# A change to a kernel

A Trainium2 kernel in raw Bass. Each change is traced through the code before it is run; then its result is given, and at the end why.

## The inputs

From the reference program:

~~~python
D_MODEL = 1024
BATCH = 1
SEQ = 256
DEPTH = 2
DEC_BATCH = 8
DEC_SEQ = 1
PAST_LEN = 2048
PAGE_SIZE = 128
N_MIXERS = 2
N_RWKV = (DEPTH + 1) // 2
N_MLA = DEPTH // 2
RW_HEAD = 64
RW_HEADS = D_MODEL // RW_HEAD
RW_DECAY_LORA = 64
RW_AAA_LORA = 64
RW_MV_LORA = 32
RW_GATE_LORA = 128
RW_GN_EPS = 64e-5
MLA_HEADS = 16
MLA_Q_LORA = 384
MLA_KV_LORA = 256
MLA_NOPE = 64
MLA_ROPE = 32
MLA_V = 64
MLA_SCALE = (MLA_NOPE + MLA_ROPE) ** -0.5
ROPE_THETA = 10000.0
Q_BLOCK = 128
PEER_HEADS = 8
PEER_N_KEYS = 128
PEER_N_EXPERTS = PEER_N_KEYS * PEER_N_KEYS
PEER_TOPK = 16
PEER_D_KEY = 256
PEER_BLOCK = 128
NORM_EPS = 1e-6
kernel_name = 'rwkv7_mla_peer_hybrid_step'
F32 = jnp.float32
~~~

The reference program's inputs, by name, type and shape:

~~~text
x_prompt: float32 [1, 256, 1024]
x_sample: float32 [8, 1, 1024]
cache_ckv: float32 [1, 160, 128, 256]
cache_kpe: float32 [1, 160, 128, 32]
page_table: int32 [8, 16]
state_wkv: float32 [1, 8, 16, 64, 64]
state_shift: float32 [1, 8, 1024]
norm_mix: float32 [2, 1024]
norm_ffn: float32 [2, 1024]
rw_mu: float32 [1, 6, 1024]
rw_w_in: float32 [1, 3, 1024, 1024]
rw_w0: float32 [1, 1024]
rw_w1: float32 [1, 1024, 64]
rw_w2: float32 [1, 64, 1024]
rw_a0: float32 [1, 1024]
rw_a1: float32 [1, 1024, 64]
rw_a2: float32 [1, 64, 1024]
rw_v0: float32 [0, 1024]
rw_v1: float32 [0, 1024, 32]
rw_v2: float32 [0, 32, 1024]
rw_g1: float32 [1, 1024, 128]
rw_g2: float32 [1, 128, 1024]
rw_k_k: float32 [1, 1024]
rw_k_a: float32 [1, 1024]
rw_r_k: float32 [1, 16, 64]
rw_ln_w: float32 [1, 1024]
rw_ln_b: float32 [1, 1024]
rw_w_out: float32 [1, 1024, 1024]
mla_w_in: float32 [1, 1024, 672]
mla_q_norm: float32 [1, 384]
mla_kv_norm: float32 [1, 256]
mla_w_qb: float32 [1, 384, 1536]
mla_w_kvb: float32 [1, 256, 2048]
mla_qn_nope: float32 [1, 64]
mla_qn_rope: float32 [1, 32]
mla_kn_nope: float32 [1, 64]
mla_kn_rope: float32 [1, 32]
mla_w_out: float32 [1, 1024, 1024]
peer_w_q: float32 [2, 1024, 2048]
peer_sub_keys: float32 [2, 2, 128, 128]
peer_u: float32 [2, 16384, 1024]
peer_v: float32 [2, 16384, 1024]
~~~

## The kernel

This version passes the check below. Parts that the changes do not touch are left out, as marked.

~~~python
from contextlib import ExitStack
import numpy as np
import concourse.bass as bass
from concourse import mybir
F32 = mybir.dt.float32
F32R = mybir.dt.float32r
F16 = mybir.dt.float16
I32 = mybir.dt.int32
U32 = mybir.dt.uint32
ALU = mybir.AluOpType
ACT = mybir.ActivationFunctionType
AX = mybir.AxisListType
P = 128
D = 1024
DC = D // P
NP_ = 256
NS = 8
T = NP_ + NS
HEADS = 16
CH = 64
NCH = NP_ // CH
QL, KVL, ROPE = 384, 256, 32
QC = QL // P
SCALE = (64 + 32) ** -0.5
EPS = 1e-6
GN_EPS = 64e-5
NPAGE = 16
PAGES = NS * NPAGE
POOL = (5 * PAGES + 3) // 4
NSLOT = 16
POOL_SLOTS = range(1, NSLOT - 1, 2)
PH = 8
TOPK = 16
SR = PH * NS
TT = [(0, 128), (128, 128), (256, 8)]
NEG = -1e30
VERY_NEG = -3e38
RING = 5
TILES = {}
_n = 0
FRONT = [("r", 8), ("k", 8), ("v", 8), ("w1", 1), ("a1", 1), ("g1", 1), ("w2", 1), ("a2", 1), ("g2", 1)]
STORED = {name: sum(n for _, n in FRONT[:i]) for i, (name, _) in enumerate(FRONT)}
FRONT = FRONT[1:2] + FRONT[3:] + FRONT[0:1] + FRONT[2:3]
STREAM_AT = [STORED[name] + i for name, n in FRONT for i in range(n)]
for _name, _count in FRONT + [("rw_out", 8), ("wq0", 16), ("peer0", 256),
                      ("mla_in", 6), ("qb", 12), ("mla_out", 8), ("wq1", 16), ("peer1", 256)]:
    TILES[_name] = _n
    _n += _count
NTILES = _n
GR = 2
HALF = P // 2
OHT = 4
GATE_UNIT = 2.0 ** 14
OHS = 2
NSETS = T // OHT
PACE = 1680
WHI = 3
GROUP_S, GROUP_U = 6, 7
NGROUP = NSETS // GROUP_S
LEAD_U = P - NGROUP * GROUP_U
TURN_AT = 46
EXP_AT = 38
def tiles_before(i):
    return LEAD_U + i // GROUP_S * GROUP_U + i % GROUP_S
def sets_before(n):
    r = n - LEAD_U
    return 0 if r < 0 else r // GROUP_U * GROUP_S + min(r % GROUP_U + 1, GROUP_S)
VECS = ["norm_mix0", "norm_mix1", "norm_ffn0", "norm_ffn1", "mu0", "mu1", "mu2", "mu3", "mu4", "mu5",
        "w0", "a0", "k_k", "k_a", "r_k", "ln_w", "ln_b"]
VCOL = {n: i * DC for i, n in enumerate(VECS)}
for _n2, _w in [("q_norm", 3), ("kv_norm", 2), ("qn_nope", 1), ("qn_rope", 1), ("kn_nope", 1), ("kn_rope", 1)]:
    VCOL[_n2] = max(VCOL.values()) + (DC if len(VCOL) == len(VECS) else _prev)
    _prev = _w
NV = VCOL["kn_rope"] + 1
CONSTS = ["ident", "ones", "iota"]
STAGE = ["bd64", "bd32", "rot", "stack", "half0", "half1", "quar0", "quar1", "quar2", "quar3"]
CCOL = {n: i * P for i, n in enumerate(CONSTS)}
CCOL["tok_of"] = len(CONSTS) * P
CCOL["head_of"] = CCOL["tok_of"] + NS
NCONST = CCOL["head_of"] + PH
SCOL = {n: i * P for i, n in enumerate(STAGE)}
SCOL["amask"] = len(STAGE) * P
SCOL["to_head"] = SCOL["amask"] + 3 * P
SCOL["of_head"] = SCOL["to_head"] + P
NSTAGE = SCOL["of_head"] + D
WMASKS = ["strict", "incl"] + [f"level{i}" for i in range(6)]
def const_arrays():
    i = np.arange(P)
    eye = np.eye(P, dtype=np.float32)
    rot = np.zeros((P, P), np.float32)
    for m in range(P):
        if m % 32 < 16:
            rot[m + 16, m] = -1.0
        else:
            rot[m - 16, m] = 1.0
    causal = np.where(i[None, :] <= i[:, None], 0.0, NEG).astype(np.float32)
# ... lines 97 to 102 left out
    tok_of = i[:, None] % NS == np.arange(NS)[None, :]
    head_of = i[:, None] // NS == np.arange(PH)[None, :]
    cols = [mats[n] for n in CONSTS] + [tok_of, head_of]
    cols += [mats[n] for n in STAGE] + [causal, np.zeros((P, P)), causal]
# ... lines 107 to 121 left out
    def __init__(self, eng):
        self.eng, self.n = eng, {}
    def next(self, sem, k=1):
        v = self.n.get(id(sem), 0) + k
        self.n[id(sem)] = v
        self.eng.wait_ge(sem, v)
    def passed(self, sem, k):
        self.n[id(sem)] = self.n.get(id(sem), 0) + k
    def count(self, sem):
        return self.n.get(id(sem), 0)
def build(nc, x_t, shift_t, vecs, consts, wmasks, rope, wstream, sub_keys, mla_w, page_table, cache_t, cache_n,
          state, y_out, ckv_out, kpe_out, wkv_p_out, shift_out, wkv_s_out):
    ctx = ExitStack()
    with ctx:
        def sb(name, cols, dt=F32):
            return ctx.enter_context(nc.sbuf_tensor(name, [P, cols], dt))
        def sem(name):
            return ctx.enter_context(nc.semaphore(name))
        HID = P * T
        X_AT = HID
        W_AT = X_AT + 2 * DC * T
        OH_AT = W_AT + WHI * D
        oh_words = OHT * 4 * P // 2
        KEY_AT = OH_AT + 2560
        ARENA = KEY_AT + OHT * P // 2 + 5 * T // 2 + 2 * T
        XN_AT = HID - DC * T
        FIXED = XN_AT - 3 * T - 4 * P
        STAGE_AT = ARENA - NSTAGE
        arena = sb("arena", ARENA)
        arena_at = nc.sbuf_base - 4 * ARENA
        assert arena_at % 32 == 0
        ring = sb("ring", RING * D)
        ring_at = nc.sbuf_base - 4 * RING * D
        xbuf = sb("xbuf", DC * T)
        xnbuf = arena[:, XN_AT:HID]
# ... lines 157 to 161 left out
        ps = ctx.enter_context(nc.psum_tensor("ps", [P, 8, 512], F32))
        scr_in = nc.dram_tensor("scr_in", [6, NS, D], F32).ap()
        scr_y = nc.dram_tensor("scr_y", [NS, D], F32).ap()
        xT = xbuf[:, :].rearrange("p (c t) -> p c t", c=DC)
        xn = xnbuf.rearrange("p (c t) -> p c t", c=DC)
        def C(name, n=P):
            if name in SCOL:
                return stage[:, SCOL[name]:SCOL[name] + n]
            return cst[:, CCOL[name]:CCOL[name] + n]
        def V(name, i=0, n=1):
            return vec[:, VCOL[name] + i:VCOL[name] + i + n]
        def vb(name, n=T):
            return V(name, 0, DC).unsqueeze(2).broadcast_to([P, DC, n])
        def slot(n):
            s = n % RING
            return ring[:, s * D:(s + 1) * D].rearrange("p (c m) -> p c m", c=DC)
        top, end = [0], [STAGE_AT]
        def A(cols, *dims):
            if top[0] < HID and top[0] + cols > FIXED:
                top[0] = HID
            a = arena[:, top[0]:top[0] + cols]
            top[0] += cols
            assert top[0] <= end[0], top[0]
            if len(dims) == 2:
                return a.rearrange("p (a b) -> p a b", b=dims[1])
            if len(dims) == 3:
                return a.rearrange("p (a b c) -> p a b c", b=dims[1], c=dims[2])
            return a
# ... lines 190 to 205 left out
        def over(view, n, *dims):
            a = view.rearrange("p c t -> p (c t)")[:, 0:n]
            if len(dims) == 2:
                return a.rearrange("p (a b) -> p a b", b=dims[1])
            if len(dims) == 3:
                return a.rearrange("p (a b c) -> p a b c", b=dims[1], c=dims[2])
            return a
# ... lines 213 to 243 left out
        H = arena[:, 0:HID].rearrange("p (n t) -> p n t", n=P)
        def halves(name, cols, at):
            assert at + cols <= ARENA
            return nc.alloc_sbuf_tensor_at(name, [P, cols], F32R, offset=arena_at + 4 * at)
        x_hi, x_lo = halves("x_hi", DC * T, X_AT), halves("x_lo", DC * T, X_AT + DC * T)
        w_hi = halves("w_hi", WHI * D, W_AT)
        ring_lo = nc.alloc_sbuf_tensor_at("ring_lo", [P, RING * D], F32R, offset=ring_at)
        h_hi, h_lo = halves("h_hi", WHI * T, OH_AT), halves("h_lo", WHI * T, OH_AT + WHI * T)
        x_half = [a[:, :].rearrange("p (c t) -> p c t", c=DC) for a in (x_hi, x_lo)]
        h_half = [a[:, :].rearrange("p (g t) -> p g t", t=T) for a in (h_hi, h_lo)]
        upper_of = lambda e: w_hi[:, e % WHI * D:(e % WHI + 1) * D]
        lower_of = lambda n: ring_lo[:, n % RING * D:(n % RING + 1) * D]
        PASSES = ((0, 0), (0, 1), (1, 0))
# ... lines 257 to 268 left out
        S = A(2 * 16 * P, 2, 16, P)
# ... lines 270 to 334 left out
        NPG = PAGES * HEADS
        SN = A(2 * NPG, PAGES, 2 * HEADS)
        SS = A(NPG, PAGES, HEADS)
# ... lines 338 to 345 left out
        PR = rs8.rearrange("p c t -> p (c t)")[:, 0:NPG].rearrange("p (g h) -> p g h", h=HEADS)
# ... lines 347 to 352 left out
        ptab = ctx.enter_context(nc.sbuf_tensor("ptab", [1, PAGES], I32))
        consts_in = sem("consts_in")
        more_in = sem("more_in")
        slot_in = [sem(f"slot_in{i}") for i in range(RING)]
        tile_used = sem("tile_used")
# ... lines 358 to 416 left out
        hi_ready = sem("hi_ready")
# ... lines 418 to 461 left out
        def page(eng, stream, at, dst, signal):
            phys = eng.value_load(ptab[0:1, bass.ds(at, 1)], min_val=0, max_val=POOL - 1)
            eng.dma_start(dst, stream[bass.ds(phys, 1), :, :].rearrange("o p n -> (o p) n")).then_inc(signal, 16)
        @block.sync
        def _(sp):
# ... lines 467 to 475 left out
            def load(n, at, it=0, step=0):
                if n >= RING:
                    sp.wait_ge(tile_used, it * step + (n + 1 - RING))
                s = n % RING
                src = wstream[at, :, :] if step == 0 else \
                    wstream[bass.ds(it * (2 * step) + at, 1), :, :].rearrange("o p n -> (o p) n")
                sp.dma_start(ring[:, s * D:(s + 1) * D], src).then_inc(slot_in[s], 16)
            def pairs(n, at):
                with sp.Fori(0, 6) as it:
                    for k in range(2 * RING):
                        load(n + k, at + 4 * (k // 2) + k % 2, it, 2 * RING)
                for k in range(12 * RING, 12 * RING + 2):
                    load(n + k, at + 4 * (k // 2) + k % 2)
            def experts(first):
                for half in range(2):
                    n, at = first + HALF * half, first + P * half
                    for k in range(2):
                        load(n + k, at + k)
                    pairs(n + 2, at + 2)
                for half in range(2):
                    n, at = first + P + HALF * half, first + P * half
                    pairs(n, at + 4)
                    for k in range(HALF - 2, HALF):
                        load(n + k, at + P - HALF + k)
# ... lines 500 to 521 left out
            def own(ins):
                steps[0] += 1
                ins.then_inc(st_step, 1)
                pool.wait_ge(st_step, steps[0])
# ... lines 526 to 542 left out
            def state_in(qd):
                pool.dma_start(st_q[qd % 2].rearrange("p v k -> p (v k)"), state[:, qd * D:(qd + 1) * D]).then_inc(st_in[qd % 2], 16)
# ... lines 545 to 592 left out
        def _(pe):
            w = Seen(pe)
            taken = [0] * 8
            def take(b, n=1):
                if taken[b]:
                    pe.wait_ge(bank_free[b], taken[b])
                taken[b] += n
            def tile(n):
                pe.wait_ge(slot_in[n % RING], 16 * (n // RING + 1))
                return slot(n)
            def mm(out, lhsT, rhs, start=True, stop=True, **kw):
                return nc.tensor.matmul(out, lhsT, rhs, start=start, stop=stop, **kw)
            def group_sums(src, n, lhsT):
                for i in range(n):
                    take(i)
                    mm(ps[:, i, 0:T], lhsT, src[:, i, :]).then_inc(for_dve, 1)
            def head_sums(src, b=0):
                take(b)
                for c in range(DC):
                    last = mm(ps[0:HEADS, b, 0:T], C("to_head")[:, c * HEADS:(c + 1) * HEADS], src[:, c, :],
                              c == 0, c == DC - 1)
                last.then_inc(for_dve, 1)
            def head_spread(rs):
                w.next(root_ready)
                for c in range(DC):
                    take(c)
                    mm(ps[:, c, 0:T], C("of_head", D)[0:HEADS, c * P:(c + 1) * P], rs).then_inc(for_dve, 1)
            def head_roots(src, rs):
                head_sums(src)
                head_spread(rs)
            def norm_sum(c):
                w.next(sq_ready)
                mm(ps[:, 4, 0:T], C("ones"), xn[:, c, :], c == 0, c == DC - 1).then_inc(sum_done, 1)
            def row_norm():
                take(4)
                for c in range(DC):
                    norm_sum(c)
            def project_and_norm(first, src):
                take(4)
                for o in range(DC):
                    project(first + o, 1, src, banks=(o % 4,))
                    if o >= 2:
                        norm_sum(o - 2)
                for c in range(DC - 2, DC):
                    norm_sum(c)
            def project(first, n, src, banks=(0, 1, 2, 3), kc=DC, rows=P):
                for o in range(n):
                    b = banks[o % len(banks)]
                    take(b)
                    wt = tile(first + o)
                    for c in range(kc):
                        last = mm(ps[0:rows, b, 0:T], wt[:, c, 0:rows], src[:, c, :], c == 0, c == kc - 1)
                    last.then_inc(tile_used, 1)
            def turn(out, src, rows=P):
                return nc.tensor.transpose(out, src, C("ident")[0:rows, 0:rows])
            def peer(layer):
                first = TILES[f"wq{layer}"]
                if layer == 1:
                    pe.wait_ge(skb_in, 16)
                for g in range(16 + 1):
                    if g < 16:
                        take(g % 2)
                        wt = tile(first + g)
                        for c in range(DC):
                            if g == 0:
                                w.next(xn_part)
                            last = mm(ps[:, g % 2, 0:T], wt[:, c, :], xn[:, c, :], c == 0, c == DC - 1)
                        last.then_inc(tile_used, 1)
                    if g >= 1:
                        w.next(q_copied)
# ... lines 663 to 674 left out
            def choices():
# ... lines 676 to 686 left out
                last.then_inc(for_dve, 1)
            def experts(layer):
                u0 = TILES[f"peer{layer}"]
                lo0, s0, h0 = 2 * P * layer, NSETS * layer, P * layer
                parts = lambda e: (upper_of(e), lower_of(u0 + e))
                pe.wait_ge(xlo_ready, layer + 1)
                marks[layer] = list(taken)
                def hidden(n):
                    b = n % 4
                    take(b)
                    pe.wait_ge(lo_ready, lo0 + n + 1)
                    wt = parts(n)
                    for c in range(DC):
                        for k, (i, j) in enumerate(PASSES):
                            last = mm(ps[:, b, 0:T], wt[i][:, c * P:(c + 1) * P], x_half[j][:, c, :],
                                      c + k == 0, c == DC - 1 and k == 2)
                    last.then_inc(tile_used, 1)
                def gate_set(i):
                    b, st = 4 + i % 4, i % OHS
                    take(b, 2)
                    pe.wait_ge(ohlow_made, s0 + i + 1)
                    pe.wait_ge(oh2g_made, s0 + i + 1)
                    for u in range(OHT):
                        for k in range(2):
                            last = mm(ps[:, b, u * P:(u + 1) * P], oh1[st][:, :, u], oh2g[st][:, k, u, :], k == 0, k == 1)
                    last.then_inc(oh_used, 1)
                def outputs(n, it=0):
# ... lines 714 to 716 left out
                    for c in range(DC):
# ... lines 718 to 723 left out
                        if n == P - 1 and c < DC - 1:
                            last.then_inc(out_made, 1)
                    last.then_inc(tile_used, 1)
                for n in range(TURN_AT):
                    hidden(n)
# ... lines 729 to 749 left out
            for c in range(DC):
                w.next(mix_ready)
                last = mm(ps[:, 0, 0:T], wt[:, c, :], mix[0][:, c, :], c == 0, c == DC - 1)
            last.then_inc(tile_used, 1)
            w.next(xn_ready)
            project(TILES["k"] + 1, 7, mix[0], banks=(1, 2, 3, 0))
# ... lines 756 to 758 left out
            for name, src, rows in [("w2", lw, 64), ("a2", la, 64), ("g2", lg, 128)]:
                w.next(lora_ready)
                wt = tile(TILES[name])
                for o in range(DC):
                    take(o % 4)
                    last = mm(ps[:, o % 4, 0:T], wt[0:rows, o, :], src[0:rows, :])
                    last.then_inc(tile_used if o == DC - 1 else for_act, 1)
            pe.wait_ge(more_in, 16 * 5)
            w.next(stat_ready)
# ... lines 768 to 774 left out
            def sample_rows(js):
                w.next(smp_ready)
                for j in js:
                    for half in range(2):
                        b = 4 + (2 * j + half) % 4
                        take(b)
                        for c in range(4):
                            last = turn(ps[0:NS, b, c * P:(c + 1) * P], smp[:, j, half * 4 + c, :])
                        last.then_inc(for_act, 1)
# ... lines 784 to 838 left out
            def level_z(x, lev):
                w.next(nt_ready[x])
                w.next(x_ready[x])
                take(4 + x)
                for q in range(4):
                    for f in range(2):
                        last = mm(ps[par[f], 4 + x, q * CH:(q + 1) * CH], q4(NTl[x][lev % 2])[par[f], q, :],
                                  q4(Xs[x])[par[f], q, :])
                last.then_inc(for_act, 1)
# ... lines 848 to 861 left out
            def solve(x):
                w.next(xt_ready[x])
                w.next(rhs_ready[x])
                take(x)
                for q in range(4):
                    for f in range(2):
                        last = mm(ps[par[f], x, q * P:(q + 1) * P], q4(XTs[x])[par[f], q, :], q4(RHS[x])[par[f], q, :])
                last.then_inc(for_act, 1)
            def chunk_maps(x):
# ... lines 871 to 874 left out
                BK = BKrow[x].rearrange("p (i j h k) -> p i j h k", i=2, j=2, h=2)
# ... lines 876 to 939 left out
            for c in range(DC):
                w.next(xn_part)
                last = mm(ps[:, 0, 0:T], wt[:, c, :], xn[:, c, :], c == 0, c == DC - 1)
            last.then_inc(tile_used, 1)
            project(TILES["mla_in"] + 1, 5, xn, banks=(1, 2, 3, 0))
            w.next(sq_ready)
# ... lines 946 to 1094 left out
            project_and_norm(TILES["mla_out"], o_t)
            peer(1)
        @block.vector
        def _(dve):
# ... lines 1099 to 1101 left out
            def own(ins):
                steps[0] += 1
                ins.then_inc(dve_step, 1)
                dve.wait_ge(dve_step, steps[0])
            def tell(*sems):
                for s in sems:
                    dve.sem_inc(s, 1)
            def tt(out, a, b, op):
                return v.tensor_tensor(out, a, b, op)
            def root(x):
                v.reciprocal(x, x).then_inc(rsq_in, 1)
                w.next(rsq_out)
            def row_root():
                rs = rsb[:, 0:T]
                w.next(sum_done, DC)
                own(v.tensor_scalar(rs, ps[:, 4, 0:T], 1.0 / D, EPS, ALU.mult, ALU.add))
                tell(bank_free[4])
                root(rs)
            def norm_chunk(gain, c):
                return v.scalar_tensor_tensor(xn[:, c, :], xT[:, c, :], V(gain, c), rsb[:, 0:T], ALU.mult, ALU.mult)
            def mixed(m, mu, c):
                return v.scalar_tensor_tensor(mix[m % 3][:, c, :], xx[:, c, :], V(f"mu{mu}", c), xn[:, c, :],
                                              ALU.mult, ALU.add)
            def row_norm(gain):
                row_root()
                for c in range(DC):
                    norm_chunk(gain, c).then_inc(xn_part, 1)
                w.next(xn_part, DC)
                tell(xn_ready)
            def take_sums(n, op):
                for i in range(n):
                    w.next(for_dve)
                    own(op(i))
                    tell(bank_free[i])
# ... lines 1136 to 1148 left out
            def residual(first):
                for o in range(DC):
                    dve.wait_ge(tile_used, first + o + 1)
                    own(tt(xT[:, o, :], ps[:, o % 4, 0:T], xT[:, o, :], ALU.add))
                    tell(x_added, bank_free[o % 4])
            def top16(rows, pace):
                n = len(rows) * (rows[0][2].shape[1] + 140)
                for vals, places, src, work in rows:
                    last = v.max(vals[:, 0:8], src)
                own(last)
                pace(n)
                for vals, places, src, work in rows:
                    v.max_index(places[:, 0:8], vals[:, 0:8], src)
                    last = v.match_replace(work, vals[:, 0:8], src, VERY_NEG)
                own(last)
                pace(2 * n)
                for vals, places, src, work in rows:
                    last = v.max(vals[:, 8:16], work)
                own(last)
                pace(n)
                for vals, places, src, work in rows:
                    last = v.max_index(places[:, 8:16], vals[:, 8:16], work)
                own(last)
                pace(n)
            def choose_head(h, pace):
                top16([(v16[:, i, 2 * h + k], i16u[:, i, 2 * h + k], S[:, i, 2 * h + k], S2[:, 2 * i + k])
                       for i in range(2) for k in range(2)], pace)
                shape = [P, TOPK, TOPK]
                for i in range(2):
                    last = tt(cand[:, i].rearrange("p (a b) -> p a b", a=TOPK),
                              v16[:, i, 2 * h].unsqueeze(2).broadcast_to(shape),
                              v16[:, i, 2 * h + 1].unsqueeze(1).broadcast_to(shape), ALU.add)
                own(last)
                pace(2 * 400)
                top16([(ts16[:, i, h], posu[:, i, h], cand[:, i], cand2[:, i]) for i in range(2)], pace)
            def choose_samples(pace):
                top16([(v16s[:, k], i16su[:, k], Ss[:, k], Ss2[:, k]) for k in range(2)], pace)
                shape = [SR, TOPK, TOPK]
                own(tt(cands.rearrange("p (a b) -> p a b", a=TOPK), v16s[:, 0].unsqueeze(2).broadcast_to(shape),
                       v16s[:, 1].unsqueeze(1).broadcast_to(shape), ALU.add))
                pace(400)
                top16([(ts16s, posus, cands, cands2)], pace)
            def gates(pace):
                for i in range(2):
                    v.tensor_copy(i16f[:, i], i16u[:, i])
                    best, pos = ts16[:, i], posu[:, i].rearrange("p h k -> p (h k)")
                    own(v.tensor_copy(smax[:, i], best[:, :, 0:1]))
                    tt(best, best, smax[:, i].broadcast_to([P, PH, TOPK]), ALU.subtract).then_inc(gate_in, 1)
                    v.tensor_scalar(abu[:, i, 0, :], pos, 4, None, ALU.logical_shift_right)
                    own(v.tensor_scalar(abu[:, i, 1, :], pos, 15, None, ALU.bitwise_and))
                    own(v.tensor_copy(abf[:, i], abu[:, i]))
                    pace(1200)
                v.tensor_copy(i16sf, i16su)
                own(v.tensor_copy(smaxs, ts16s[:, 0:1]))
# ... lines 1203 to 1205 left out
                own(v.tensor_copy(abfs, abus))
                pace(600)
                def one_hot(i, k):
                    return tt(eqs[k].rearrange("p h (a b) -> p (h a) b", a=TOPK),
                              abf[:, i, k, :].unsqueeze(2).broadcast_to([P, P, TOPK]),
                              C("iota")[:, 0:TOPK].unsqueeze(1).broadcast_to([P, P, TOPK]), ALU.is_equal)
                def keys(i, k):
                    return tt(eq_rows(eqs[k]), eq_rows(eqs[k]), key_of(i, k), ALU.mult)
                def take(i, k):
                    return v.tensor_reduce(sel[:, i, k, :], eqs[k].rearrange("p h (a b) -> p (h a) b", a=TOPK), AX.X,
                                           ALU.add)
                for i in range(2):
                    one_hot(i, 0)
                    pace(2190)
                    own(one_hot(i, 1))
                    pace(2190)
                    keys(i, 0)
                    pace(2190)
                    own(keys(i, 1))
                    pace(2190)
                    take(i, 0)
                    pace(2190)
                    own(take(i, 1))
                    pace(2190)
                    w.next(gate_exp)
                    best, sums = ts16[:, i], smax[:, i]
                    own(v.tensor_reduce(sums.rearrange("p h o -> p (h o)"), best, AX.X, ALU.add))
                    own(v.reciprocal(sums, sums))
                    tt(sel[:, i, 2, :].rearrange("p (h k) -> p h k", h=PH), best,
                       sums.broadcast_to([P, PH, TOPK]), ALU.mult).then_inc(sel_ready, 1)
                    w.next(sel_ready)
                square = [SR, TOPK, TOPK]
# ... lines 1238 to 1246 left out
                w.next(gate_exp)
                own(v.tensor_reduce(smaxs, ts16s, AX.X, ALU.add))
                own(v.reciprocal(smaxs, smaxs))
                own(tt(sels[:, 2], ts16s, smaxs.broadcast_to([SR, TOPK]), ALU.mult))
                wide = [SR, 3, PH, TOPK]
                tt(selx, sels.unsqueeze(2).broadcast_to(wide),
                   C("head_of", PH)[0:SR].unsqueeze(1).unsqueeze(3).broadcast_to(wide), ALU.mult).then_inc(sel_ready, 1)
                w.next(sel_ready)
            def peer(layer):
                row_norm(f"norm_ffn{layer}")
                w.next(xhi_ready)
                tt(x_lo[:, :], xnbuf, x_hi[:, :].bitcast(F32), ALU.subtract).then_inc(xlo_ready, 1)
                v.tensor_copy(keys8, C("iota").unsqueeze(2).broadcast_to([P, P, OHT]))
                u0 = TILES[f"peer{layer}"]
                lo0, s0, h0, p0 = 2 * P * layer, NSETS * layer, P * layer, (P - LEAD_U) * layer
                hid, sets, done = marks[layer], marks["sets", layer], marks["done", layer]
                split, work = [0], [0]
                def lower(e, it=0):
                    dve.wait_ge(hi_ready, it * 15 + (lo0 + e + 1))
                    n = u0 + e
                    tt(lower_of(n), slot(n).rearrange("p c m -> p (c m)"), upper_of(e).bitcast(F32),
                       ALU.subtract).then_inc(lo_ready, 1)
                def no_pace(cols):
                    pass
                def pace(cols):
                    work[0] += cols
                    while work[0] >= PACE:
                        work[0] -= PACE
                        if split[0] < TURN_AT + WHI:
                            lower(split[0])
                            split[0] += 1
                for h in range(PH):
                    w.next(s_copied, 2)
                    if h == PH // 2:
                        pace(WHI * PACE)
                    choose_head(h, pace if h >= PH // 2 else no_pace)
                w.next(s_copied)
                choose_samples(pace)
                gates(pace)
                pace(TURN_AT * PACE)
                for i, (t0_, nt) in enumerate(TT):
                    w.next(for_dve)
                    own(v.tensor_copy(idx[:, :, t0_:t0_ + nt],
                                      ps[:, 4 + i, 0:3 * P].rearrange("p (k n) -> p k n", k=3)[:, :, 0:nt]))
                    tell(bank_free[4 + i])
                v.tensor_copy(idxh[:, 0:2, :], idx[:, 0:2, :])
                own(v.tensor_scalar(rest, idx[:, 2, :], GATE_UNIT, None, ALU.mult))
                own(v.tensor_copy(idxh[:, 2, :], rest))
                tt(low, rest, idxh[:, 2, :], ALU.subtract).then_inc(low_ready, 1)
                def one_hots(i):
                    st = i % OHS
                    these = lambda lo, n: idxh[:, lo:lo + n, i * OHT:(i + 1) * OHT]
                    if i >= OHS:
                        dve.wait_ge(oh_used, s0 + i - OHS + 1)
                    tt(oh1[st], keys8, these(0, 1).broadcast_to([P, P, OHT]), ALU.is_equal)
                    if i >= OHS:
                        dve.wait_ge(ohlow_made, s0 + i - OHS + 1)
                    tt(oh2[st], keys8.rearrange("p n u -> p u n"),
                       idxh[:, 1, i * OHT:(i + 1) * OHT].unsqueeze(2).broadcast_to([P, OHT, P]), ALU.is_equal).then_inc(oh2_made, 1)
                    dve.wait_ge(oh2_made, s0 + i + 1)
                    tt(oh2g[st][:, 0], oh2[st],
                       idxh[:, 2, i * OHT:(i + 1) * OHT].unsqueeze(2).broadcast_to([P, OHT, P]),
                       ALU.mult).then_inc(oh2g_made, 1)
                def hidden_made(n):
                    dve.wait_ge(bank_free[n % 4], hid[n % 4] + n // 4 + 1)
                def gate_all(i):
                    b, d = 4 + i % 4, tiles_before(i)
                    these = H[:, 0:d, i * OHT:(i + 1) * OHT]
                    hidden_made(d - 1)
                    dve.wait_ge(bank_free[b], sets[b] + 2 * (i // 4) + 1)
                    tt(these, ps[:, b, :].rearrange("p (t n) -> p n t", t=OHT)[:, 0:d, :], these, ALU.mult
                       ).then_inc(bank_free[b], 1)
                def gate_part(n):
                    these = H[:, n, 0:OHT * sets_before(n)]
                    hidden_made(n)
                    tt(these, hpart[:, (n - LEAD_U) % 2, 0:OHT * sets_before(n)], these, ALU.mult).then_inc(part_used, 1)
                def hidden_lower(n, it=0):
                    dve.wait_ge(hhi_ready, it * 15 + (h0 + n + 1))
                    of = H[:, n, :] if n < 8 else H[:, bass.ds(it * 15 + n, 1), :].rearrange("p o t -> p (o t)")
                    tt(h_half[1][:, n % WHI, :], of, h_half[0][:, n % WHI, :].bitcast(F32), ALU.subtract
                       ).then_inc(h_ready, 1)
# ... lines 1328 to 1351 left out
                for c in range(DC):
                    b = (4 + c) % 8
                    if c < DC - 1:
                        w.next(out_made)
                    else:
                        dve.wait_ge(tile_used, u0 + 2 * P)
                    own(v.scalar_tensor_tensor(xT[:, c, :], ps[:, b, 0:T], 1.0 / GATE_UNIT, xT[:, c, :], ALU.mult, ALU.add))
                    tell(x_added, bank_free[b])
            def sample_sums(c):
                qd = c // 2
                if c % 2 == 0:
                    w.next(st_kk)
                    v.tensor_reduce(skk, st_tmp, AX.X, ALU.add).then_inc(st_sum, 1)
                else:
                    w.next(st_rr)
                    v.tensor_reduce(y_smp[:, 16 * qd:16 * qd + 16], st_tmp, AX.X, ALU.add).then_inc(st_done, 1)
# ... lines 1368 to 1379 left out
            for m, mu in enumerate([1, 4, 5, 0, 3]):
                if m >= 2:
                    dve.wait_ge(tile_used, users[m - 2])
                for c in range(DC):
                    last = mixed(m + 1, mu, c)
# ... lines 1385 to 1410 left out
            tt(Kb, Kb, kk_t[:, :, 0:NP_], ALU.mult)
            dve.wait_ge(tile_used, TILES["g1"] + 1)
            own(tt(kb, Bb, k_t[:, :, 0:NP_], ALU.mult))
            own(tt(Bb, Bb, a_t[:, :, 0:NP_], ALU.mult))
# ... lines 1415 to 1430 left out
            def mask(m):
                return wm[:, m, :].unsqueeze(1).broadcast_to([P, 4, CH])
            def mask2(m):
                return wm[:, m, :].unsqueeze(1).unsqueeze(1).broadcast_to([P, 2, 2, CH])
# ... lines 1435 to 1451 left out
            def level_x(x, lev):
                w.next(for_dve)
                own(v.tensor_copy(Xs[x], ps[:, 6 + x, 0:256]))
                tell(x_ready[x])
                if lev == 4:
                    tell(bank_free[6 + x])
                if lev + 2 < 6:
                    tt(q4(NTl[x][lev % 2]), q4(LT[x]), mask(2 + lev + 2), ALU.mult).then_inc(nt_ready[x], 1)
            def chunk_maps(c):
                w.next(for_dve)
                chunks = lambda a: a.rearrange("p (j f t) -> p f j t", j=2, f=2)
                part = lambda i: ps[:, 4:6, i * P:(i + 1) * P].rearrange("p f (j t) -> p f j t", j=2)
                blocks = lambda a: a.rearrange("p (j f) k -> p f j k", f=2)
                own(tt(chunks(Rb[:, c, :]), part(0), chunks(Rb[:, c, :]), ALU.add))
                own(v.tensor_copy(chunks(y_t[:, c, 0:NP_]), part(1)))
                own(tt(blocks(ETi[:, c]), part(2),
                       C("stack")[:, 0:64].unsqueeze(1).unsqueeze(1).broadcast_to([P, 2, 2, 64]), ALU.add))
                own(v.tensor_copy(blocks(Hk[:, c]), part(3)))
                tell(bank_free[4], bank_free[5], pair_done)
# ... lines 1471 to 1548 left out
            def masked_query(h):
                s = h % 2
                v.tensor_scalar(qm[s][:, 0, :], qn[:, h // 2, 0:NP_], C(f"half{h % 2}", 1), None, ALU.mult)
                v.tensor_scalar(qm[s][:, 1, :], qr[:, h // 4, 0:NP_], C(f"quar{h % 4}", 1), None, ALU.mult
                                ).then_inc(qm_ready, 1)
# ... lines 1554 to 1597 left out
            def page_lower(n, it=0):
                dve.wait_ge(pghi_ready, it * 4 + (n + 1))
                tt(pg_half[1][:, n % 4], cpT[n % 4][:, 0:2, :], pg_half[0][:, n % 4].bitcast(F32), ALU.subtract
                   ).then_inc(pg_ready, 1)
            def page_sums(n, it):
                b = 2 * (n % 2)
                at = it * 4 + n
                dve.wait_ge(bank_free[b], it * 2 + (base[b] + n // 2 + 1))
                v.tensor_reduce(SS[:, bass.ds(at, 1), :].rearrange("p o h -> p (o h)"),
                                sqp[n % 2].rearrange("p (h d) -> p h d", h=HEADS), AX.X, ALU.add).then_inc(sqp_used, 1)
                dve.wait_ge(page_used, it * 4 + (n + 1))
                v.tensor_copy(SN[:, bass.ds(at, 1), :].rearrange("p o h -> p (o h)"), ps[:, 4 + n % 2, 0:32]
                              ).then_inc(bank_free[4 + n % 2], 1)
# ... lines 1611 to 1673 left out
            residual(TILES["mla_out"])
            peer(1)
        @block.scalar
        def _(act):
            w = Seen(act)
            steps = [0]
            def own(ins):
                steps[0] += 1
                ins.then_inc(act_step, 1)
                act.wait_ge(act_step, steps[0])
            def fn(out, in_, func=ACT.Copy, **kw):
                return nc.scalar.activation(out, in_, func, **kw)
            def tell(*sems):
                for s in sems:
                    act.sem_inc(s, 1)
            def row_norm(first=False):
                for c in range(DC):
                    if not first:
                        w.next(x_added)
                    fn(xn[:, c, :], xT[:, c, :], ACT.Square).then_inc(sq_ready, 1)
                root(rsb[:, 0:T])
            def root(x):
                w.next(rsq_in)
                fn(x, x, ACT.Sqrt).then_inc(rsq_out, 1)
            def peer(layer):
                row_norm()
                first = TILES[f"wq{layer}"]
                if layer == 0:
                    act.wait_ge(wkv_sent, 16)
                    act.wait_ge(st_out, 64)
                else:
                    act.wait_ge(lat_sent, 32)
                act.wait_ge(xn_ready, 2 * layer + 2)
                fn(x_hi[:, :], xnbuf).then_inc(xhi_ready, 1)
                for g in range(17):
                    if g < 16:
                        act.wait_ge(tile_used, first + g + 1)
                        fn(qs_all[:, g % 2, g // 2 * NS:(g // 2 + 1) * NS], ps[:, g % 2, NP_:T])
                        own(fn(qb[g % 2], ps[:, g % 2, 0:NP_]))
                        tell(q_copied, bank_free[g % 2])
                    if g >= 1:
                        w.next(for_act)
                        b = 2 + g % 2
                        own(fn(S[:, :, g - 1, :], ps[:, b, 0:2 * P].rearrange("p (i n) -> p i n", i=2)))
                        tell(bank_free[b], s_copied)
                w.next(for_act)
                own(fn(Ss, ps[0:SR, 3, 0:2 * P].rearrange("p (k n) -> p k n", k=2)))
                tell(bank_free[3], s_copied)
                u0 = TILES[f"peer{layer}"]
                s0, p0 = NSETS * layer, (P - LEAD_U) * layer
                done = marks["done", layer]
                def upper(e, it=0):
                    n = u0 + e
                    act.wait_ge(slot_in[n % RING], it * 48 + 16 * (n // RING + 1))
                    if e >= WHI:
                        act.wait_ge(tile_used, it * 15 + (n - WHI + 1))
                    fn(upper_of(e), slot(n).rearrange("p c m -> p (c m)")).then_inc(hi_ready, 1)
                def gelu(n):
                    b, m = n % 4, OHT * sets_before(n)
                    act.wait_ge(tile_used, u0 + n + 1)
                    if m:
                        r = n - LEAD_U
                        if r >= 2:
                            act.wait_ge(part_used, p0 + r - 1)
                        last = fn(hpart[:, r % 2, 0:m], ps[:, b, 0:m], ACT.Gelu_apprx_tanh)
                    if m < T:
                        last = fn(H[:, n, m:T], ps[:, b, m:T], ACT.Gelu_apprx_tanh)
                    last.then_inc(bank_free[b], 1)
                def gate_low(i):
                    st = i % OHS
                    act.wait_ge(oh2_made, s0 + i + 1)
                    if i >= OHS:
                        act.wait_ge(oh_used, s0 + i - OHS + 1)
                    for u in range(OHT):
                        last = fn(oh2g[st][:, 1, u, :], oh2[st][:, u, :], scale=low[:, i * OHT + u:i * OHT + u + 1])
                    last.then_inc(ohlow_made, 1)
                def keep_gates(i):
                    b, d = 4 + i % 4, tiles_before(i)
                    act.wait_ge(oh_used, s0 + i + 1)
                    fn(H[:, d:P, i * OHT:(i + 1) * OHT], ps[:, b, :].rearrange("p (t n) -> p n t", t=OHT)[:, d:P, :]
                       ).then_inc(bank_free[b], 1)
                def hidden_upper(n, it=0):
                    if n >= WHI:
                        act.wait_ge(tile_used, it * 15 + (u0 + P + n - WHI + 1))
                    of = H[:, n, :] if n < 8 else H[:, bass.ds(it * 15 + n, 1), :].rearrange("p o t -> p (o t)")
                    fn(h_half[0][:, n % WHI, :], of).then_inc(hhi_ready, 1)
                for e in range(WHI):
                    upper(e)
                for n in range(LEAD_U):
                    if n == EXP_AT:
                        for i in range(2):
                            w.next(gate_in)
                            fn(ts16[:, i], ts16[:, i], ACT.Exp).then_inc(gate_exp, 1)
                        w.next(gate_in)
                        fn(ts16s, ts16s, ACT.Exp).then_inc(gate_exp, 1)
                    gelu(n)
                    upper(n + WHI)
                    if n == TURN_AT + 1:
                        act.wait_ge(low_ready, layer + 1)
                    if 0 < n - TURN_AT <= OHS:
                        gate_low(n - TURN_AT - 1)
                for g in range(NGROUP):
                    for k in range(GROUP_S):
                        n = LEAD_U + g * GROUP_U + k
                        keep_gates(g * GROUP_S + k)
                        gelu(n)
                        upper(n + WHI)
                        if g * GROUP_S + k + OHS < NSETS:
                            gate_low(g * GROUP_S + k + OHS)
                    n = LEAD_U + g * GROUP_U + GROUP_U - 1
                    gelu(n)
                    upper(n + WHI)
                last = 4 + (NSETS - 1) % 4
                act.wait_ge(bank_free[last], done[last])
                for n in range(WHI):
                    hidden_upper(n)
                for n in range(5):
                    upper(P + n + WHI)
                    hidden_upper(n + WHI)
                act.wait_ge(part_used, p0 + P - LEAD_U)
                with act.Fori(0, 8) as it:
                    for n in range(5, 20):
                        upper(P + n + WHI, it)
                        hidden_upper(n + WHI, it)
            act.wait_ge(consts_in, 16 * 3)
            row_norm(True)
            def sample_rows(js):
                for j in js:
                    for half in range(2):
                        b = 4 + (2 * j + half) % 4
                        at = (j % 2) * D + half * 512
                        w.next(for_act)
                        own(fn(rows_sb[j // 2][:, at:at + 512], ps[0:NS, b, :]))
                        tell(smp_rows, bank_free[b])
            def copies(name, dst, lo, hi):
                for o in range(lo, hi):
                    act.wait_ge(tile_used, TILES[name] + o + 1)
                    own(fn(dst[:, o, :], ps[:, o % 4, 0:T]))
                    tell(bank_free[o % 4])
            copies("k", k_t, 0, 8)
            tell(proj_copied)
            for m, (name, dst, f, rows) in enumerate([("w1", lw, ACT.Tanh, 64), ("a1", la, ACT.Copy, 64),
                                                      ("g1", lg, ACT.Sigmoid, 128)]):
                act.wait_ge(tile_used, TILES[name] + 1)
                own(fn(dst[0:rows, :], ps[0:rows, m, 0:T], f))
                tell(lora_ready, bank_free[m])
            for name, dst in (("w2", ld_t), ("a2", a_t), ("g2", g_t)):
                for o in range(DC):
                    if o == DC - 1:
                        act.wait_ge(tile_used, TILES[name] + 1)
                    else:
                        w.next(for_act)
                    src = ps[:, o % 4, 0:T]
                    if name == "g2":
                        own(fn(dst[:, o, :], src))
                    else:
                        own(fn(dst[:, o, :], src, ACT.Sigmoid, bias=V("w0" if name == "w2" else "a0", o)))
                    tell(bank_free[o % 4])
                if name != "g2":
# ... lines 1833 to 1849 left out
            def chunk_rows(x):
                w.next(for_act)
                rows = ps[:, 0, :].rearrange("p (i j h n) -> p i j h n", i=2, j=2, h=2)
                own(fn(Vrow[x], rows[:, 0]))
                own(fn(RHS[x].rearrange("p (h j n) -> p j h n", h=2, j=2)[:, :, :, 0:64], rows[:, 1]))
                tell(rows_act, bank_free[0])
            def level_z(x):
                w.next(for_act)
                own(fn(Zs[x], ps[:, 4 + x, 0:256]))
                tell(z_ready[x], bank_free[4 + x])
            def level_x(x, lev):
                w.next(for_act)
                own(fn(XTs[x], ps[:, 2 + x, 0:256]))
                tell(xt_ready[x])
                if lev == 5:
                    tell(bank_free[2 + x])
            def begin(x):
                w.next(for_act)
                own(fn(q4(RHS[x])[:, :, 64:128], q4(ps[:, x, 0:256])))
                tell(rhs_ready[x], bank_free[x])
                level_x(x, 0)
            def solve(x):
                w.next(for_act)
                own(fn(nWU[x], ps[:, x, :], ACT.Copy, scale=-1.0))
                tell(nwu_ready[x], bank_free[x])
# ... lines 1875 to 1889 left out
            act.wait_ge(shift_sent, 16)
            peer(0)
            row_norm()
            for o in range(6):
                act.wait_ge(tile_used, TILES["mla_in"] + o + 1)
                dst = cq[:, o, :] if o < 3 else ckv[:, o - 3, :] if o < 5 else kp
                own(fn(dst, ps[:, o % 4, 0:T]))
                tell(bank_free[o % 4])
# ... lines 1898 to 1901 left out
            for o in range(12):
                act.wait_ge(tile_used, TILES["qb"] + o + 1)
                own(fn(qn[:, o, :] if o < 8 else qr[:, o - 8, :], ps[:, o % 4, 0:T]))
                tell(bank_free[o % 4])
            for o in range(DC):
# ... lines 1907 to 1941 left out
            def page_upper(n, it=0):
                act.wait_ge(page_in[n % 4], it * 16 + 16 * (n // 4 + 1))
                fn(pg_half[0][:, n % 4], cpT[n % 4][:, 0:2, :]).then_inc(pghi_ready, 1)
            def squares(n, it):
                b = 2 * (n % 2)
                act.wait_ge(for_act, it * 4 + (fa + n + 1))
                act.wait_ge(sqp_used, it * 4 + (n + 1))
                fn(sqp[n % 2].rearrange("p (a n) -> p a n", a=2), ps[:, b:b + 2, :], ACT.Square
                   ).then_inc(bank_free[b], 1)
# ... lines 1951 to 1972 left out
def kernel(**inputs):
# ... lines 1974 to 1977 left out
    def chunks(x):
        return con(x.T.reshape(DC, P, -1).transpose(1, 0, 2))
    def tiles(wt, cols=P):
        k, m = wt.shape
        out = np.zeros((m // cols, P, DC, P), np.float32)
        out[:, :, :k // P, :cols] = wt.reshape(k // P, P, m // cols, cols).transpose(2, 1, 0, 3)
        return out.reshape(-1, P, D)
    def hidden_rows(wt):
        out = np.zeros((1, P, D), np.float32)
        out[0, :wt.shape[0]] = wt
        return out
    def experts(u, vt):
        ut = u.reshape(P, P, DC, P).transpose(1, 3, 2, 0).reshape(P, P, D)
        vt = vt.reshape(P, P, D).transpose(1, 0, 2)
        out = []
        for lo in (0, HALF):
            out.append(ut[lo:lo + GR])
            for g in range(lo + GR, lo + HALF, GR):
                out += [ut[g:g + GR], vt[g - GR:g]]
            out.append(vt[lo + HALF - GR:lo + HALF])
        return out
# ... lines 1999 to 2007 left out
    for n, rep in (("mla_qn_nope", 2), ("mla_qn_rope", 4), ("mla_kn_nope", 2), ("mla_kn_rope", 4)):
        vecs.append(np.tile(f[n][0], rep)[:, None])
# ... lines 2010 to 2012 left out
    w_in = np.concatenate([w_in[:, :QL + KVL], np.tile(w_in[:, QL + KVL:], (1, 4))], 1)
# ... lines 2014 to 2030 left out
    cache_t = con(np.concatenate([ckv_pool.transpose(0, 2, 1).reshape(POOL, 2, P, P).transpose(0, 2, 1, 3),
                                  np.tile(f["cache_kpe"][0].transpose(0, 2, 1), (1, 4, 1))[:, :, None, :]], 2)
# ... lines 2033 to 2042 left out
    for n, a in ins.items():
        arrays[f"in_{n}"] = a
        args.append(nc.dram_tensor(f"in_{n}", a.shape, mybir.dt.from_np(a.dtype), kind="ExternalInput").ap())
    for n, shape in outs.items():
        args.append(nc.dram_tensor(f"out_{n}", shape, F32, kind="ExternalOutput").ap())
# ... lines 2048 to 2060 left out
~~~

## The check

Each version is built for the chip and then run in the instruction-level simulator with its race detector on. The run must end, and the outputs must be finite and agree with the reference within bounds. A version can fail by a data race, a semaphore race, a deadlock, NaN or inf, wrong values, a read of memory that it has not written, or a refusal by the build. The simulator fills memory that was never written with NaN and refuses most reads of bytes that still belong to an earlier tile. The race detector takes semaphore waits and drains, with what follows from them, as order. Queue order serves between TensorE's matmuls and transposes, except in the row-tile case below; on another engine it does not order a compute instruction's write after an earlier compute instruction's read, whatever the distance. It also counts as data races, when nothing orders them, two engines on one PSUM bank and 32-partition quadrant, reads included; two matmuls from different row tiles of one tiling mode into one bank and quadrant; and two Pool instructions in which different Q7 cores both read or both write the same 16 partitions, the cores being counted from each operand's start partition. A wait on an engine's compute instruction covers its earlier compute instructions. Most reads of SBUF or PSUM bytes last written under another tensor's name are refused, padding included.

## Change 1, to the kernel above

~~~diff
--- before.py
+++ after.py
@@ -1277,9 +1277,9 @@
                             split[0] += 1
                 for h in range(PH):
                     w.next(s_copied, 2)
-                    if h == PH // 2:
+                    if h == PH - 1:
                         pace(WHI * PACE)
-                    choose_head(h, pace if h >= PH // 2 else no_pace)
+                    choose_head(h, pace if h == PH - 1 else no_pace)
                 w.next(s_copied)
                 choose_samples(pace)
                 gates(pace)
@@ -1705,6 +1705,13 @@
                     act.wait_ge(lat_sent, 32)
                 act.wait_ge(xn_ready, 2 * layer + 2)
                 fn(x_hi[:, :], xnbuf).then_inc(xhi_ready, 1)
+                u0 = TILES[f"peer{layer}"]
+                def upper(e, it=0):
+                    n = u0 + e
+                    act.wait_ge(slot_in[n % RING], it * 48 + 16 * (n // RING + 1))
+                    if e >= WHI:
+                        act.wait_ge(tile_used, it * 15 + (n - WHI + 1))
+                    fn(upper_of(e), slot(n).rearrange("p c m -> p (c m)")).then_inc(hi_ready, 1)
                 for g in range(17):
                     if g < 16:
                         act.wait_ge(tile_used, first + g + 1)
@@ -1716,18 +1723,13 @@
                         b = 2 + g % 2
                         own(fn(S[:, :, g - 1, :], ps[:, b, 0:2 * P].rearrange("p (i n) -> p i n", i=2)))
                         tell(bank_free[b], s_copied)
+                    if 16 - WHI <= g < 16:
+                        upper(g - (16 - WHI))
                 w.next(for_act)
                 own(fn(Ss, ps[0:SR, 3, 0:2 * P].rearrange("p (k n) -> p k n", k=2)))
                 tell(bank_free[3], s_copied)
-                u0 = TILES[f"peer{layer}"]
                 s0, p0 = NSETS * layer, (P - LEAD_U) * layer
                 done = marks["done", layer]
-                def upper(e, it=0):
-                    n = u0 + e
-                    act.wait_ge(slot_in[n % RING], it * 48 + 16 * (n // RING + 1))
-                    if e >= WHI:
-                        act.wait_ge(tile_used, it * 15 + (n - WHI + 1))
-                    fn(upper_of(e), slot(n).rearrange("p c m -> p (c m)")).then_inc(hi_ready, 1)
                 def gelu(n):
                     b, m = n % 4, OHT * sets_before(n)
                     act.wait_ge(tile_used, u0 + n + 1)
@@ -1757,8 +1759,6 @@
                         act.wait_ge(tile_used, it * 15 + (u0 + P + n - WHI + 1))
                     of = H[:, n, :] if n < 8 else H[:, bass.ds(it * 15 + n, 1), :].rearrange("p o t -> p (o t)")
                     fn(h_half[0][:, n % WHI, :], of).then_inc(hhi_ready, 1)
-                for e in range(WHI):
-                    upper(e)
                 for n in range(LEAD_U):
                     if n == EXP_AT:
                         for i in range(2):
~~~

### Trace

1. The diff, hunk by hunk.
 - DVE `peer`: the opening `pace(WHI * PACE)` moves from h = 4 to h = 7. `choose_head` gets the real `pace` only for h = 7, and `no_pace` for h = 0..6. Touches `split`, `work`, `hi_ready`, `lo_ready`, `ring_lo`.
 - ACT `peer`: `u0` and `upper` are defined before the 17-trip loop (`slot_in`, `tile_used`, `hi_ready`, `w_hi`).
 - ACT loop: `upper(0)`, `upper(1)`, `upper(2)` are called at g = 13, 14, 15.
 - The old definitions and the old `for e in range(WHI): upper(e)` go away.

2. Can the early `upper` calls stall ACT? With `u0 = first + 16`, `upper(0)` waits for `slot_in` of tile first+16. Its load waits `tile_used >= n + 1 - RING` = first+12. At g = 13 ACT has already passed `tile_used >= first + 14`. Tiles first+17 and first+18 need first+13 and first+14, against first+15 and first+16 passed at g = 14 and 15. For e < 3 there is no `tile_used` wait inside `upper`. No stall; the removed block carried only these same `slot_in` waits.

3. Bytes of the early writes: `upper_of(0..2)` is `w_hi`, arena columns from `W_AT` = HID + 2·8·264, 3072 columns wide. `x_hi` and `x_lo` end exactly at `W_AT`. The stage constants start at ARENA − 2816; ARENA − OH_AT = 2560 + 256 + 660 + 528 = 4004, so they start 1188 columns above `OH_AT`, clear of `w_hi`. Where `qb` and the sub-keys sit is in left-out lines, so an overlap with PE's reads at g = 14..16 stays undecided. The operands themselves are unchanged: an SBUF fp32 read and an F32R write on ACT.

4. DVE's first paced work: at h = 7 `pace(5040)` runs `lower(0..2)`, which wait `hi_ready` up to lo0+3. ACT supplies these at g = 13..15. `s_copied` for h = 7 is met by ACT's g = 15 and g = 16 trips. These three proceed.

5. Do enough `lower` calls happen before DVE waits on ACT's exponentials? In `gates`, i = 0, DVE reaches `w.next(gate_exp)`. ACT increments `gate_exp` only in `if n == EXP_AT`, n = 38, after `gelu(37)`. `gelu(37)` waits `tile_used >= u0 + 38`, so PE must finish `hidden(37)`, which waits `lo_ready >= lo0 + 38`. So 38 `lower` calls must come from `pace` before that wait.

6. Columns counted by `pace`, PACE = 1680.
 - `choose_head`: four rows of 128 give n = 4·268 = 1072, paced n + 2n + n + n = 5360. Then 800. Then two rows of 256: n = 792, giving 3960. Total 10120.
 - `choose_samples`: n = 536 gives 2680, then 400, then n = 396 gives 1980. Total 5060.
 - `gates` before the first `gate_exp` wait: 2·1200 + 600 + 6·2190 = 16140.
 - Before the change: 5040 + 4·10120 + 5060 + 16140 = 66720, which is 39 calls. 39 ≥ 38, so it works with one to spare.
 - After: 5040 + 10120 + 5060 + 16140 = 36360, which is 21 calls (35280, remainder 1080).

7. Following the shortage. `lower(0..20)` give `lo_ready` = lo0 + 21. PE completes `hidden(0)` to `hidden(20)` and waits in `hidden(21)` for lo0 + 22. ACT passes `gelu(20)`, issues `upper(23)`, then waits in `gelu(21)` for `tile_used >= u0 + 22`. It never reaches n = 38. DVE sits in `w.next(gate_exp)`. The cycle is DVE → ACT → PE → DVE.

8. Could something else supply the missing 17? `pace(TURN_AT * PACE)` comes after `gates(pace)` returns, too late. The left-out lines of `gates` before this wait are 1203 to 1205, three lines next to the sample copies, which the diff does not touch. Filling the gap would take 38·1680 − 36360 = 27480 more columns, while the passing version needs none from them. The printed paces around them are 1200 and 600. `no_pace` has body `pass`, so h = 0..6 contribute nothing.

9. Are the intermediate `lower` calls themselves reachable? `lower(3)` waits for `upper(3)`, issued after `gelu(0)`; that needs `hidden(0)`, which needs no more of `lo_ready` than lo0 + 1. The chain advances tile by tile until the paced supply ends at 21. `slot_in` keeps pace, since loads follow `tile_used`.

10. Weighing: the early `w_hi` writes leave one layout question open, with no printed line showing a conflict. The shortage of `lower` calls is arithmetic, holds on every schedule and strikes already in layer 0. The forecast is a hang, with DVE at `gate_exp`, ACT at `gelu(21)` and PE at `hidden(21)`.

Verdict before the run: it deadlocks (chance of passing: 3 in 100).

### Result

The version deadlocked.

~~~text
DeadlockException: Deadlock detected!
simulate(): machine quiescent with 47 timeline(s) still parked — deadlock:
  core 0 I-1309: parked on SemWait { wait: SyncWait { sync_type: semaphore, id: 168, ant_name: Some("x_added"), wait_mode: sem_ge_imm, wait_value: Some(16), wait_reg: None }, receive_overhead_ns: 8 }
  core 0 I-17133: parked on SemWait { wait: SyncWait { sync_type: semaphore, id: 194, ant_name: Some("gate_exp"), wait_mode: sem_ge_imm, wait_value: Some(1), wait_reg: None }, receive_overhead_ns: 7 }
  core 0 I-22131: parked on SemWait { wait: SyncWait { sync_type: semaphore, id: 107, ant_name: Some("tile_used"), wait_mode: sem_ge_imm, wait_value: Some(76), wait_reg: None }, receive_overhead_ns: 8 }
  core 0 I-26189: parked on SemWait { wait: SyncWait { sync_type: semaphore, id: 107, ant_name: Some("tile_used"), wait_mode: sem_ge_reg, wait_value: None, wait_reg: Some("SP_tmp_226") }, receive_overhead_ns: 0 }
[cut]
~~~

## Trying a fix

Steps 5 to 7 found this fault. `gate_exp` at 1 is DVE's wait in `gates`; `tile_used` at 76 is u0 + n + 1 with u0 = 54, so `gelu(21)`. The printed message is cut before PE's wait. `EXP_AT` must fit 21 `lower` calls.

~~~diff
--- before.py
+++ after.py
@@ -60,5 +60,5 @@
 LEAD_U = P - NGROUP * GROUP_U
 TURN_AT = 46
-EXP_AT = 38
+EXP_AT = 20
 def tiles_before(i):
     return LEAD_U + i // GROUP_S * GROUP_U + i % GROUP_S
~~~

Before trip 20 ACT needs `hidden(19)`, hence 20 `lower` calls; DVE supplies 21. In the other direction, the third `gate_in` likely follows 13 calls, and ACT has issued 23 `upper` calls. No `gelu` loses an ordering. Left-out lines remain a risk: the early `upper` writes to `w_hi` may overlap the query or sub-key buffers. That doubt weighs less than the counted slack. Chance of passing: 80 in 100.

The patched version passed the check.

The run confirms that the cycle is gone and that the early `upper` calls pass; the patched version was not run on a chip. It cures the fault and keeps both parts of the change. The 13 calls that the try counts before the third `gate_in` rest on left-out lines of `gates`. `PACE` at 894 would supply 38 calls instead.

## Why change 1 failed

The rule is in the code's own waits: every `lower` call that PE needs before ACT reaches trip `EXP_AT` must come from `pace` before DVE waits for the exponentials. The four paced heads protected this before the change, with one call to spare.

A chip would be harmed too (not run). The Trainium skill's page on debugging hangs names an unsatisfiable set of semaphore waits as a cause of a hang, and these waits are in the program itself.

The trace in hindsight. The forecast was right, and steps 5 to 7 decided it. The message bears out both waits that it names there. Recounted, the columns and calls of step 6 and the gap of step 8 hold. Step 3 left the place of `qb` and the sub-keys open on left-out lines; the pass of the patched version, which keeps the early `upper` calls, settles that the check finds no fault there. Step 8 leaned on three unprinted lines of `gates`; the printed `tile_used` value shows that they did not supply the missing calls.

To carry over. When a change removes calls that pace one engine's side work into a long section, count the work items still issued before that section's next wait on another engine, and compare them with the item index at which that other engine raises the signal.
